# A change to a kernel

A Trainium2 kernel in Tile. Each change is traced through the code before it is run; then its result is given, and at the end why.

## The inputs

From the reference program:

~~~python
D_MODEL = 1024
BATCH = 1
SEQ = 1024
DEPTH = 2
GRID_W = 64
CTX_LEN = 256
N_EVEN = (DEPTH + 1) // 2
N_ODD = DEPTH // 2
EPS = 1e-6
ROPE_BASE = 10000.0
F32 = jnp.float32
S5_WIDTH = D_MODEL // 2
S5_GROUP = 16
S5_GROUPS = S5_WIDTH // S5_GROUP
S5_STATE = 64
MLA_HEADS = 8
MLA_NOPE = 64
MLA_ROPE = 32
MLA_V = 64
MLA_Q_RANK = D_MODEL // 4
MLA_KV_RANK = D_MODEL // 8
ATT_BLOCK = 128
EVEN_SIZES = (S5_WIDTH, MLA_Q_RANK, MLA_KV_RANK, MLA_ROPE)
EVEN_IN = sum(EVEN_SIZES)
EVEN_MIX = S5_WIDTH + MLA_HEADS * MLA_V
RET_HEADS = 4
RET_DK = 128
RET_DV = 128
RET_CHUNK = 128
RET_QK = RET_HEADS * RET_DK
RET_VW = RET_HEADS * RET_DV
RET_DECAY_OFFSETS = (0.0, 0.5)
HG_HEADS = 4
HG_DK = 128
HG_DV = 128
HG_CHUNK = 64
HG_QK = HG_HEADS * HG_DK
HG_VW = HG_HEADS * HG_DV
ODD_SIZES = (RET_QK, RET_QK, RET_VW, RET_VW, HG_QK, HG_QK, HG_QK, HG_VW, HG_VW)
ODD_IN = sum(ODD_SIZES)
ODD_MIX = RET_VW + HG_VW
D_FF = -(-8 * D_MODEL // (3 * 256)) * 256
~~~

The reference program's inputs, by name, type and shape:

~~~text
x: float32 [1, 1024, 1024]
c: float32 [1, 1024]
ctx: float32 [1, 256, 1024]
c_ctx: float32 [1024]
w_mod: float32 [2, 1024, 6144]
b_mod: float32 [2, 6144]
norm1_g: float32 [2, 1024]
norm2_g: float32 [2, 1024]
ffn_w1: float32 [2, 1024, 2816]
ffn_w3: float32 [2, 1024, 2816]
ffn_w2: float32 [2, 2816, 1024]
w_in_even: float32 [1, 1024, 928]
w_out_even: float32 [1, 1024, 1024]
s5_a_re: float32 [1, 2, 32, 64]
s5_a_im: float32 [1, 2, 32, 64]
s5_log_dt: float32 [1, 2, 32]
s5_b_re: float32 [1, 2, 32, 64, 16]
s5_b_im: float32 [1, 2, 32, 64, 16]
s5_c_re: float32 [1, 2, 32, 16, 64]
s5_c_im: float32 [1, 2, 32, 16, 64]
s5_d: float32 [1, 512]
s5_w_glu: float32 [1, 512, 512]
mla_q_norm: float32 [1, 256]
mla_w_uq: float32 [1, 256, 768]
mla_kv_norm: float32 [1, 128]
mla_w_ukv: float32 [1, 128, 1024]
w_in_odd: float32 [1, 1024, 4608]
w_out_odd: float32 [1, 1024, 1024]
ret_gn: float32 [1, 512]
hg_lb_logits: float32 [2, 512]
hg_gn: float32 [1, 512]
final_norm: float32 [1024]
~~~

## The kernel

This version passes the check below. Parts that the changes do not touch are left out, as marked.

~~~python
import itertools
import math
import types
import concourse.bass as bass
import concourse.tile as tile
from concourse import mybir
F32 = mybir.dt.float32
F32R = mybir.dt.float32r
I32 = mybir.dt.int32
AF = mybir.ActivationFunctionType
ALU = mybir.AluOpType
AX = mybir.AxisListType
PSUM = bass.MemoryType.PSUM
DRAM = bass.MemoryType.DRAM
P = 128
D = 1024
KT = D // P
CTX = 256
LAT = 1024
T = CTX + LAT
# ... lines 21 to 25 left out
SEGS = ((0, 256, 1), (256, 512, 0), (768, 512, 0))
HALF = (640, 512)
HSEGS = (((0, 384, 0), (384, 256, 0)), ((0, 384, 0), (384, 256, 1)))
QSEGS = ((0, 0, 384, 256), (0, 384, 256, 640), (1, 0, 384, 896), (1, 384, 256, 0))
NCH = T // 8
def build(tc, a):
    nc = tc.nc
    V, S, G, PE, Q = nc.vector, nc.scalar, nc.gpsimd, nc.tensor, nc.sync
    SC = 96.0 ** -0.5
    def tt(e, out, in0, in1, op):
        return e.tensor_tensor(out=out, in0=in0, in1=in1, op=op)
    def stt(out, in0, scalar, in1, op0, op1):
        return V.scalar_tensor_tensor(out=out, in0=in0, scalar=scalar, in1=in1, op0=op0, op1=op1)
    con = tc.alloc_tile_pool(name="con", bufs=1)
    big = tc.alloc_tile_pool(name="big", bufs=1)
    xpool = [None]
    def xa_tile(shape, dt, name):
        if xpool[0] is not None:
            xpool[0].release()
        xpool[0] = tc.alloc_tile_pool(name="xa_" + name, bufs=1, side="right", reuse_waits="tile")
        return xpool[0].tile(shape, dt, name=name)
    dram = tc.alloc_tile_pool(name="dram", bufs=1, space=DRAM)
    ident = con.tile([P, P], F32, name="ident")
    Q.dma_start(out=ident, in_=a["ident"])
    cols = con.tile([P, 64], F32, name="cols")
    Q.dma_start(out=cols, in_=a["cols"])
# ... lines 52 to 60 left out
    Q.dma_start(out=bmod, in_=a["bmod"])
    mod = con.tile([P, 2, 6, 2, KT], F32, name="mod")
# ... lines 63 to 68 left out
    Q.dma_start(out=cin, in_=a["cin"])
    cst = con.tile([P, KT, 32], F32, name="cst")
    V.memset(cst, 0.0)
    S.activation(out=cst[:, :, 0:2], in_=cin, func=AF.Silu)
# ... lines 73 to 76 left out
    S.activation(out=lb[:, 1:3], in_=lb[:, 1:3], func=AF.Exp)
    tt(V, lb[:, 2], lb[:, 1], lb[:, 2], ALU.add)
    V.reciprocal(out=lb[:, 2], in_=lb[:, 2])
    tt(V, lb[:, 0], lb[:, 1], lb[:, 2], ALU.mult)
    V.tensor_scalar(out=lb[:, 1], in0=lb[:, 0], scalar1=-1.0, scalar2=1.0, op0=ALU.mult, op1=ALU.add)
    def mod_done(l, part, ps, pp):
        sb = con.tile([P, 256], F32, name="modsb", tag="msb")
        S.copy(out=sb, in_=ps)
# ... lines 85 to 95 left out
        ps = []
# ... lines 97 to 132 left out
    def rsqrt(out, src, n, scale=1.0):
        v = con.tile([P, 8], F32, name="rsv", tag="rsv", bufs=2)[:, :n]
        V.tensor_scalar(out=v, in0=src, scalar1=scale, scalar2=EPS, op0=ALU.mult, op1=ALU.add)
        tt(G, out, v, nhalf[:, :n], ALU.pow)
    def rstd_col(acc, n, width, pp, tag="aux", bufs=1):
# ... lines 138 to 144 left out
    def rstd_bc(rs, n, pp, tag="aux", bufs=1):
        pr = pp.tile([P, 512], F32, name="prow", tag=tag, bufs=bufs)
# ... lines 147 to 151 left out
    def split(e_hi, hi, lo, src):
        if e_hi is S:
            S.copy(out=hi, in_=src)
        else:
            e_hi.tensor_copy(out=hi, in_=src)
        tt(V, lo, src, hi.bitcast(F32), ALU.subtract)
    def norm_parts(x, pr, l, ps_, pa, hi, lo, wp, seg, tag="sq", bufs=3, width=512):
        t0, n, m = seg
# ... lines 160 to 178 left out
    def norm_apply(x, pr, l, ps_, pa, hi, lo, wp, seg, tag="sq", bufs=2, width=512):
# ... lines 180 to 187 left out
        PE.matmul(ps, wh, xh, start=start, stop=False)
        PE.matmul(ps, wh, xl, start=False, stop=False)
        PE.matmul(ps, wl, xh, start=False, stop=stop)
# ... lines 191 to 193 left out
        return V.tensor_scalar(out=out, in0=in0, scalar1=s1, scalar2=s2, op0=op0, op1=op1)
# ... lines 195 to 220 left out
        are, aim = prm[:, 0], prm[:, 1]
        dt, w1, w2, w3, mag = [new() for _ in range(5)]
# ... lines 223 to 252 left out
        V.reciprocal(out=den, in_=den)
# ... lines 254 to 275 left out
        V.tensor_copy(out=L12[:, 1, 1], in_=pwi[:, 8])
# ... lines 277 to 318 left out
        Q.dma_start(out=m_d[:, d, :, g0:g0 + 4].rearrange("p i g j k -> p i (g j k)"), in_=bm)
# ... lines 320 to 345 left out
        Q.dma_start(out=dk, in_=a["s5_mask"])
# ... lines 347 to 362 left out
    sa = tc.alloc_tile_pool(name="s5a", bufs=1, side="right", reuse_waits="tile")
    pp = tc.alloc_tile_pool(name="p1", bufs=1, reuse_waits="tile", space=PSUM)
    wp = tc.alloc_tile_pool(name="w1", bufs=1, reuse_waits="tile")
    prm = sa.tile([P, 3, 32], F32, name="prm")
    Q.dma_start(out=prm, in_=a["s5_a"])
# ... lines 368 to 375 left out
        t0, n, m = seg
        Q.dma_start(out=x[:, :, t0:t0 + n], in_=a["xT"][:, :, t0:t0 + n])
    early = wp.tile([P, 5120], F32, name="early", tag="early")
    ring = itertools.cycle([early[:, D * i:D * i + D] for i in range(4)])
    us = itertools.cycle([early[:, 4096 + 512 * i:4608 + 512 * i] for i in range(2)])
    def wev(src, raws=None):
        wh = wp.tile([P, KT, P], F32R, name="wh", tag="wh", bufs=3)
        wl = wp.tile([P, KT, P], F32R, name="wl", tag="wl", bufs=3)
# ... lines 384 to 386 left out
        for i, raw in enumerate(raws):
# ... lines 388 to 394 left out
    def wev_all(src, raws=None):
# ... lines 396 to 399 left out
        def __init__(self, seg):
            self.seg, self.k = seg, 0
            self.acc = xpool[0].tile([P, 512], F32, name="acc", bufs=2)
# ... lines 403 to 413 left out
        def col(self):
            return rstd_col(self.acc, self.seg[1], 0, pp, "pt")
    def mm_k(ps, w, seg, k):
        t0, n, m = seg
        mm3(ps, w[0][:, k, :], w[1][:, k, :], hh[:, k, t0:t0 + n], hl[:, k, t0:t0 + n], k == 0, k == KT - 1)
    def proj_mm(w, seg):
        ps = pp.tile([P, 512], F32, name="psmm", tag="mm", bufs=3)[:, :seg[1]]
# ... lines 421 to 424 left out
        t0, n, m = seg
        uS = next(us)[:, :n].rearrange("p (s n) -> p s n", s=8)
        S.copy(out=uS.rearrange("p s n -> p n s")[:, :, ::-1], in_=ps.rearrange("p (n s) -> p n s", s=8))
        Q.dma_start(out=u_d[:, i, :, t0 // 8:(t0 + n) // 8].rearrange("s c n -> c s n"), in_=uS)
# ... lines 429 to 431 left out
        for _ in range(n):
# ... lines 433 to 436 left out
        for _ in range(n):
# ... lines 438 to 441 left out
        t0, n, m = seg
# ... lines 443 to 471 left out
        st = [Stats(seg) for seg in SEGS[:2]]
# ... lines 473 to 479 left out
        pr = rstd_bc(rs, CTX, pp)
# ... lines 481 to 495 left out
        Q.dma_start(out=bcb[:, :, 0:512], in_=a["s5_bc"][:, 0:2].rearrange("p f g k -> p f (g k)"))
        Q.dma_start(out=bcc[:, :, 0:512], in_=a["s5_bc"][:, 2:4].rearrange("p f g k -> p f (g k)"))
# ... lines 498 to 509 left out
        pr = rstd_bc(rs, 512, pp)
        fm(2)
        rs, prev = three(w, SEGS[1], pr, prev, st[2].col, lambda k: st[2].step(2 if k == 0 else 1 if k < 7 else 0))
        pr = rstd_bc(rs, 512, pp)
        fm(4)
        _, prev = three(w, SEGS[2], pr, prev, None, lambda k: None)
# ... lines 516 to 522 left out
    sb = tc.alloc_tile_pool(name="s5b", bufs=1, side="right", reuse_waits="tile")
    xpool[0] = None
# ... lines 525 to 529 left out
        for _ in range(n):
# ... lines 531 to 533 left out
    def raw():
        return sb.tile([P, KT, P], F32, name="wraw", tag="raw", bufs=3)
# ... lines 536 to 543 left out
        Q.dma_start(out=ug[16 * s:16 * s + 16], in_=u_d[s].rearrange("t (g k) n -> k (t g) n", k=16))
    Q.dma_start(out=ug_d, in_=ug)
    s5q(2)
    def lat_norm(seg):
        t0, n, m = seg
# ... lines 549 to 561 left out
    ws = [wev_all(a["w_even"][4 + i], [raw()]) for i in range(3)]
# ... lines 563 to 569 left out
    Q.dma_start(out=rope, in_=a["rope_m"])
    wkr = wp.tile([P, KT, 2, 64], F32R, name="wkr", tag="wh", bufs=3)
    rw = raw()[:, :, 0:64]
    Q.dma_start(out=rw, in_=a["w_kr"])
    split(S, wkr[:, :, 0], wkr[:, :, 1], rw)
    for (t0, n, m) in SEGS:
        ps = pp.tile([P, 512], F32, name="psmm", tag="mm", bufs=3)
# ... lines 577 to 583 left out
        S.copy(out=kt2[0:64, :n], in_=ps[64:128, :n])
# ... lines 585 to 590 left out
        S.copy(out=kt2[0:32, :n].bitcast(F32R), in_=kt1[0:32, :n])
        tt(V, kt1[0:32, :n], kt1[0:32, :n], kt2[0:32, :n], ALU.subtract)
        Q.dma_start(out=kr_d[0, :, tsl], in_=kt2[0:32, :n])
        Q.dma_start(out=kr_d[1, :, tsl], in_=kt1[0:32, :n])
# ... lines 595 to 599 left out
    for (src, th, tl) in ((a["w_uk"], ukh, ukl), (a["w_uv"], uvh, uvl)):
        rw = t512("wraw")
        Q.dma_start(out=rw, in_=src.rearrange("p h c -> p (h c)"))
# ... lines 603 to 608 left out
        Q.dma_start(out=ml[:, :gn], in_=min_d[:, d, g0:g0 + gn])
# ... lines 610 to 621 left out
    for j, (t0, n, m) in enumerate(SEGS):
# ... lines 623 to 628 left out
    Q.dma_start(out=wq, in_=a["w_uqr"])
# ... lines 630 to 632 left out
        for (t0, n, m) in SEGS:
# ... lines 634 to 662 left out
    def attention(wp, pp):
# ... lines 664 to 672 left out
        wx = [wp.tile([P, D], F32R, name=f"wx{i}") for i in range(4)]
# ... lines 674 to 687 left out
        def steps(n):
            for _ in range(n):
                i = next(scan, None)
                if i is not None:
                    s5_step(i)
        def w_unit(p):
            raw = wp.tile([P, 2, P], F32, name="wqr", tag="mo", bufs=2)
# ... lines 695 to 704 left out
        def q_unit(p, s):
            t0, n, m = SEGS[s]
            tsl = slice(t0, t0 + n)
            wh, wl = wqs[p % 2][:, 0], wqs[p % 2][:, 1]
# ... lines 709 to 719 left out
        def block(p, s, b):
            B = types.SimpleNamespace(p=p, s=s, b=b, ctx=s == 0, pt=[None] * 4, ph={})
            B.nk = 2 if B.ctx else 10
            B.st = wp.tile([P, 4, 4], F32, name="st", bufs=3)
# ... lines 724 to 739 left out
        def s_exp(B, j, sp):
            pt = wp.tile([P, T], F32, name="pt", bufs=8)
            for i, ps in enumerate(sp):
                if B.ctx:
                    o, st, dd = pt[:, i * CTX:(i + 1) * CTX], B.st[:, i, 3:4], den[:, B.p, i // 2, 8 + i % 2, 0:1]
                    B.pt[i] = o
                else:
                    o, st = pt[:, 512 * i:min(512 * i + 512, T)], B.st[:, j, 3:4]
# ... lines 748 to 774 left out
            of = wp.tile([P, 512], F32, name="of", bufs=2)
# ... lines 776 to 783 left out
        def o_load(*ps):
            if not flat:
                flat.extend(big.tile([P, KT * T], F32R, name=n, tag=t) for n, t in (("mh", "H1"), ("ml", "H0")))
# ... lines 787 to 839 left out
        def r_out(p0, p1):
            n = 20 * (p1 - p0)
            pr = pp.tile([P, 512], F32, name="pr", tag="S", bufs=4)[:, :P]
# ... lines 843 to 847 left out
        def y_load(i):
            ys.append(wp.tile([P, 8, NCH], F32, name="ys", tag="kb", bufs=4))
            Q.dma_start(out=ys[i].rearrange("p t n -> p (t n)"), in_=y_d[i])
        def y_gelu(i):
            yg.append(wp.tile([P, T], F32, name="yg", tag="pt", bufs=8))
            S.activation(out=yg[i].rearrange("p (n t) -> p t n", t=8), in_=ys[i], func=AF.Gelu_apprx_tanh)
        def y_split(i):
            tag, n = (("kb", 4), ("pt", 8))[i // 2]
            yh.append(wp.tile([P, T], F32R, name="yh", tag=tag, bufs=n))
            yl.append(wp.tile([P, T], F32R, name="yl", tag=tag, bufs=n))
# ... lines 858 to 866 left out
        slots = [(None, [(q_unit, 0, 1)])]
# ... lines 868 to 888 left out
        slots = slots[::-1]
        n = 0
        while slots or cq or px or pc or pd:
# ... lines 892 to 896 left out
            pair = cq.pop(0) if cq and (n > 5) else None
# ... lines 898 to 946 left out
        return yg, yh, yl, wx, [wp.tile([P, w], F32, name=n, bufs=2)[:, :512] for n, w in (("of", 512), ("mo", 576))]
# ... lines 948 to 953 left out
    wp = tc.alloc_tile_pool(name="w2b", bufs=1, reuse_waits="tile")
    pp = tc.alloc_tile_pool(name="p2b", bufs=1, reuse_waits="tile", space=PSUM)
    flat = []
    with tc.manual_schedule():
        yg, yh, yl, wx, sgs = attention(wp, pp)
# ... lines 959 to 965 left out
    xpool[0] = tc.alloc_tile_pool(name="nrm", bufs=1, side="right", reuse_waits="tile")
# ... lines 967 to 973 left out
        Q.dma_start(out=r0[j], in_=a["w_oe"][0, :, 4 * j:4 * j + 4])
    for i in range(4):
# ... lines 976 to 980 left out
        raw = wp.tile([P, 4, P], F32, name="wgr", tag="t2k", bufs=6)
        Q.dma_start(out=raw, in_=a["w_glu"][i])
        wh = wp.tile([P, 4, P], F32R, name="wgh", tag="t2k", bufs=6)
        wl = wp.tile([P, 4, P], F32R, name="wgl", tag="t2k", bufs=6)
        split(S, wh, wl, raw)
        for (hf, c0, n, t0) in QSEGS:
# ... lines 987 to 996 left out
    for t0, n, m in HSEGS[0]:
        pre.append(pp.tile([P, 512], F32, name="pso", tag="S", bufs=4))
# ... lines 999 to 1003 left out
    def wunit(src, rp=None):
        raw = rp.tile([P, KT, P], F32, name="fraw", bufs=4) if rp else ww.tile([P, KT, P], F32, name="wraw", tag="wr", bufs=2)
        Q.dma_start(out=raw, in_=src)
        wh = ww.tile([P, KT, P], F32R, name="wh", tag="wh", bufs=2)
        wl = ww.tile([P, KT, P], F32R, name="wl", tag="wl", bufs=2)
        split(S, wh, wl, raw)
        return wh, wl
    def two(n, l):
        xa_tile([P, 1], F32, "x%d" % l)
        return [xpool[0].tile([P, KT, n], F32, name=f"x{i}") for i in range(2)]
    class Acc:
        def __init__(self, pool, segs, pre=""):
            self.acc = [pool.tile([P, n], F32, name=f"acc{pre}{i}") for i, (t0, n, m) in enumerate(segs)]
            self.segs, self.rs = segs, [None] * len(segs)
        def add(self, i, xd, d, pool, e=G):
            t0, n, m = self.segs[i]
            src, acc = xd[:, t0:t0 + n], self.acc[i]
            if d == 0:
                S.activation(out=acc, in_=src, func=AF.Square)
            else:
                sq = pool.tile([P, XW], F32, name="sq", tag="pu", bufs=PUB)[:, :n]
                S.activation(out=sq, in_=src, func=AF.Square)
                tt(e, acc, acc, sq, ALU.add)
        def col(self, i, pp):
            self.rs[i] = rstd_col(self.acc[i], self.segs[i][1], 0, pp)
        def bc(self, i, pp):
            return rstd_bc(self.rs[i], self.segs[i][1], pp)
    MIXK = (4, 5, 6, 7, 0, 1, 2, 3)
    def out_proj(l, x, load, w, hi, lo, segs, acc, pool, pp, order, pre=(), late=None, rp=None, save=None):
        ws = [None] * len(pre)
        for d in range(KT):
            done = d < len(pre)
            while len(ws) < min(d + 2, KT):
                ws.append(wunit(w[len(ws)], rp if len(ws) > len(pre) + 1 else None))
            if not done:
                wh, wl = ws[d]
            load(d)
            if late and d == 2:
                late()
            for i, (t0, n, m) in enumerate(segs):
                tsl = slice(t0, t0 + n)
                if done:
                    ps = pre[d][i]
                else:
                    ps = pp.tile([P, 512], F32, name="pso", tag="p", bufs=6)
# ... lines 1049 to 1055 stand in the diff
        for i, (t0, n, m) in enumerate(segs):
            if i == 0:
                Q.dma_start(out=save, in_=x)
            acc.col(i, pp)
            pr = acc.bc(i, pp)
            for k in range(KT):
                h = x[:, k, t0:t0 + n]
                stt(h, h, mod[:, l, pa, m, k:k + 1], pr, ALU.mult, ALU.mult)
                S.activation(out=h, in_=h, func=AF.Identity, bias=mod[:, l, ps_, m, k:k + 1])
            yield
            yield
    def combos(x, nh, ops, xs):
        b11, b12 = x[:, 0:4, 0:nh], x[:, 0:4, nh:2 * nh]
        b21, b22 = x[:, 4:8, 0:nh], x[:, 4:8, nh:2 * nh]
        kk = [slice(0, 2), slice(2, 4)]
        def cut(i, src):
            for k in kk:
                split(S, ops[i][0][:, k], ops[i][1][:, k], src[:, k])
        def sub(out, in0, in1):
            for k in kk:
                tt(G, out[:, k], in0[:, k], in1[:, k], ALU.subtract)
        sub(b12, b12, b11)
        yield
        cut(0, b11)
        cut(1, b12)
        sub(b12, b22, b12)
        cut(2, b12)
        sub(b11, b12, b11)
        cut(3, b22)
        sub(b12, b21, b12)
        cut(4, b11)
        cut(5, b21)
        cut(6, b12)
        Q.dma_start(out=x, in_=xs)
        yield
    class Ffn:
        def __init__(self, l, nh, segs, ops, ring, pool, rpool, pp, fill=lambda raw: iter(())):
            self.l, self.nh, self.segs, self.ops, self.ring, self.pool, self.pp = l, nh, segs, ops, ring, pool, pp
            self.pend, self.rpool, self.tpool = None, rpool, pool
            self.fill = fill(self.raw)
            self.pre = [self.raws("ffn_w1", 0), self.raws("ffn_w3", 0)]
        def wsplit(self, src, s0=0):
# ... lines 1098 to 1101 left out
        def raw(self, src):
            r = self.rpool.tile([P, KT, P], F32, name="fraw", bufs=4)
            Q.dma_start(out=r if len(src.shape) == 3 else r.rearrange("p k c -> p (k c)"), in_=src)
            return r
        def raws(self, n, j):
            return [self.raw(a[n][self.l, 2 * j + i]) for i in range(2)]
        def wset(self, n, j):
            r1, r2 = self.pre.pop(0) if self.pre else self.raws(n, j)
            a11, a12, a21, a22 = r1[:, 0:4], r1[:, 4:8], r2[:, 0:4], r2[:, 4:8]
            s = [self.pool.tile([P, 4, P], F32, name="fsum", bufs=2) for _ in range(2)]
            w = [self.wsplit(a11)]
            tt(G, s[0], a21, a22, ALU.add)
            w.append(self.wsplit(s[0]))
            tt(G, s[1], s[0], a11, ALU.subtract)
            w.append(self.wsplit(s[1]))
            tt(G, s[0], a12, s[1], ALU.subtract)
            w.append(self.wsplit(s[0]))
            tt(G, a21, a11, a21, ALU.subtract)
            w.append(self.wsplit(a21))
            w.append(self.wsplit(a12))
            w.append(self.wsplit(a22))
            return w
        def ps(self):
            return self.pp.tile([P, 512], F32, name="psf", tag="p", bufs=6)
        def tmp(self):
            return self.tpool.tile([P, XW], F32, name="pu", tag="pu", bufs=PUB)[:, :self.nh]
        def seven(self, w, o, done, order=range(7)):
            nh = self.nh
            A, B, C = [self.ps()[:, :nh] for _ in range(3)]
            def prod(ps, i, start):
                (wh, wl), (xh, xl) = w[i], self.ops[i]
                for k in range(4):
                    mm = [(wh, xh), (wh, xl), (wl, xh)]
                    for j, (u, v) in enumerate(mm):
                        PE.matmul(ps, u[:, k], v[:, k], start=start and k == 0 and j == 0, stop=(k == 3 and j == 2),
                                  skip_group_check=True)
            p1, p5, u2, u3 = [self.tmp() for _ in range(4)]
            def step(i):
                if i == 0:
                    prod(A, 0, True)
                    S.copy(out=p1, in_=A)
                elif i == 1:
                    prod(C, 1, True)
                    S.copy(out=p5, in_=C)
                elif i == 2:
                    prod(B, 2, True)
                    tt(V, u2, p1, B, ALU.add)
                elif i == 3:
                    prod(C, 3, False)
                    tt(V, o[0], u2, C, ALU.add)
                    done(1, o[0])
                elif i == 4:
                    prod(B, 4, False)
                    tt(V, u3, p1, B, ALU.add)
                    tt(G, o[2], u3, p5, ALU.add)
                    done(3, o[2])
                elif i == 5:
                    prod(A, 5, False)
                    done(0, A)
                else:
                    prod(B, 6, False)
                    tt(V, o[1], p1, B, ALU.add)
                    done(2, o[1])
            for i in order:
                step(i)
        def pair(self, j):
            nh = self.nh
            s = self.pool.tile([P, 4, nh], F32, name="s")
            c = self.pool.tile([P, 3, nh], F32, name="c")
            g = [self.pool.tile([P, 4, nh], F32R, name=n) for n in ("gh", "gl")]
            self.seven(self.wset("ffn_w1", j), [s[:, i] for i in (1, 2, 3)],
                       lambda i, v: S.activation(out=s[:, i], in_=v, func=AF.Silu))
            self.w2()
            if 0 < j < NF // 2 - 1:
                next(self.fill, None)
            def gate(i, v):
                tt(G if i and j < NF // 2 - 1 else V, s[:, i], s[:, i], v, ALU.mult)
                split(S, g[0][:, i], g[1][:, i], s[:, i])
            self.seven(self.wset("ffn_w3", j), [c[:, i] for i in range(3)], gate)
            g = [v.rearrange("p (f t) n -> p f (t n)", f=2) for v in g]
            self.pend = j, g
        def w2_load(self):
            j, g = self.pend
            r = [self.raw(a["ffn_w2"][self.l, (2 * j + i) * P:(2 * j + i + 1) * P]) for i in range(2)]
            return [[self.wsplit(r[i][:, 4 * h:4 * h + 4]) for i in range(2)] for h in range(2)]
        def w2_units(self, w, units):
            g, x = self.pend[1], self.x
            ps = [self.ps() for _ in units]
            for f in range(2):
                for u, (i, d) in enumerate(units):
                    t0, n, m = self.p_segs[i]
                    wh, wl = w[d // 4][f]
                    mm3(ps[u][:, :n], wh[:, d % 4], wl[:, d % 4], g[0][:, f, t0:t0 + n], g[1][:, f, t0:t0 + n],
                        f == 0, f == 1)
            for u, (i, d) in enumerate(units):
                t0, n, m = self.p_segs[i]
                xd = x[:, d, t0:t0 + n]
                stt(xd, ps[u][:, :n], mod[:, self.l, 5, m, d:d + 1], xd, ALU.mult, ALU.add)
# ... lines 1200 to 1204 left out
                for u in us[first:]:
                    self.w2_units(w, [u])
            self.pend = None
        def run(self, p, x, mid):
            self.x, self.p_segs = x, self.segs[p]
            for j in range(NF // 2):
# ... lines 1211 to 1218 stand in the diff
            if i not in self.w:
                r1, r2 = self.r
                a11, a12, a21, a22 = r1[:, 0:4], r1[:, 4:8], r2[:, 0:4], r2[:, 4:8]
                if i == 1:
                    src = self.f.fsum()
# ... lines 1224 to 1230 stand in the diff
                    src = self.s[0]
                    tt(G, src, a12, self.s[1], ALU.subtract)
                elif i == 4:
                    src = a21
                    tt(G, src, a11, a21, ALU.subtract)
                else:
                    src = {0: a11, 5: a12, 6: a22}[i]
                o = next(self.f.ring)
                o = [o[:, 512 * i:512 * i + 512].rearrange("p (k c) -> p k c", c=P) for i in range(2)]
                split(S, o[0], o[1], src)
                self.w[i] = o
            return self.w[i]
    class Gate:
        def __init__(self, l, nh, ops, ring, raw):
            self.l, self.nh, self.ops, self.ring, self.rawt = l, nh, ops, ring, raw
            self.pre = []
            self.pre = [[self.raw(a[n][l, i]) for i in range(2)] for n in ("ffn_w1", "ffn_w3")]
        def pools(self, spool, tpool, pp):
            self.spool, self.tpool, self.pp = spool, tpool, pp
        def raw(self, src):
            r = self.rawt()
            Q.dma_start(out=r if len(src.shape) == 3 else r.rearrange("p k c -> p (k c)"), in_=src)
# ... lines 1253 to 1260 stand in the diff
                if n not in st:
                    st[n] = self.pp.tile([P, 512], F32, name="psf", tag="p", bufs=6)[:, :nh]
                return st[n]
            def tmp(n):
                st[n] = self.spool.tile([P, nh], F32, name="pu", bufs=3)
                return st[n]
            def prod(n, i, start):
                (wh, wl), (xh, xl) = w.get(i), self.ops[i]
                for k in range(4):
                    for j, (u, v) in enumerate([(wh, xh), (wh, xl), (wl, xh)]):
                        PE.matmul(ps(n), u[:, k], v[:, k], start=start and k == 0 and j == 0, stop=(k == 3 and j == 2),
                                  skip_group_check=True)
                return st[n]
            def step(i):
                if i == 0:
                    v = prod("A", 0, True)
                    S.copy(out=tmp("p1"), in_=v)
                elif i == 1:
                    v = prod("C", 1, True)
                    S.copy(out=tmp("p5"), in_=v)
                elif i == 2:
                    tt(V, o[0], st["p1"], prod("B", 2, True), ALU.add)
                elif i == 3:
                    tt(V, o[0], o[0], prod("C", 3, False), ALU.add)
                    done(1, o[0])
                elif i == 4:
                    tt(V, o[2], st["p1"], prod("B", 4, False), ALU.add)
                    tt(G, o[2], o[2], st["p5"], ALU.add)
                    done(3, o[2])
                elif i == 5:
                    done(0, prod("A", 5, False))
                else:
# ... lines 1293 to 1299 stand in the diff
            c = []
            def gate(i, v):
                tt(V, s[:, i], s[:, i], v, ALU.mult)
                have.add(i)
                if i == 3:
                    store(3, b22)
                if i in (1, 3) and {1, 3} <= have:
                    tt(G, c[3], b22, b12, ALU.subtract)
# ... lines 1308 to 1351 stand in the diff
            q, c = {0: (0, 0), 5: (1, 0), 6: (1, 512)}[i]
# ... lines 1353 to 1374 stand in the diff
        v = [t[:, i:i + n] for t, t0, t1 in parts for i in range(t0, t1 - n + 1, n)]
        return v[:c]
    def stats(acc, segs, x, pool):
        for d in range(0, KT, 2):
            for d in (d, d + 1):
                for i in range(len(segs)):
                    acc.add(i, x[:, d], d, pool)
            yield
    def mix2(*v):
        return [x for y in zip(*v) for x in y]
    XW, PUB = 384, 5
    x_d = dram.tile([P, KT, T], F32, name="x_d")
    xs_d = dram.tile([2, P, KT, HALF[0]], F32, name="xs_d")
    x = two(HALF[0], 2)
    wf = tc.alloc_tile_pool(name="w5", bufs=1, reuse_waits="tile")
    pp = tc.alloc_tile_pool(name="p5", bufs=1, reuse_waits="tile", space=PSUM)
    opx = wf.tile([P, 7680], F32R, name="opx")
    accs = [Acc(xpool[0], HSEGS[0])]
    fr = tc.alloc_tile_pool(name="fr", bufs=1, side="right", reuse_waits="tile")
    for _ in range(4):
        fr.tile([P, KT, P], F32, name="fraw", bufs=4)
    v = slots([(opx, 0, 7680), (flat[0], 0, 5120), (flat[1], 0, 5120)], 1280, 14)
    ops = [[v[2 * i + j].rearrange("p (k t) -> p k t", k=4) for j in range(2)] for i in range(7)]
    rs = mix2(*[slots([(f, 5120, 10240)], 1024, 5) for f in flat])
    ww = tc.alloc_tile_pool(name="ww", bufs=1, reuse_waits="tile")
    for p in range(2):
        if p:
            accs.append(Acc(xpool[0], HSEGS[p]))
        def load(d):
            if p == 0:
                Q.dma_start(out=x[0][:, d], in_=a["xT"][:, d, CTX:CTX + HALF[0]])
            else:
                Q.dma_start(out=x[1][:, d, 0:384], in_=a["xT"][:, d, CTX + HALF[0]:T])
                Q.dma_start(out=x[1][:, d, 384:], in_=a["xT"][:, d, 0:CTX])
        out_proj(0, x[p], load, a["w_oe"], mh[p], ml[p], HSEGS[p], accs[p], ww, pp, OK, () if p else [pre])
        if p == 0:
            for _ in itertools.chain(prep(0, 3, 4, x[0], accs[0], HSEGS[0], xs_d[0], pp), combos(x[0], 320, ops, xs_d[0])):
                pass
    ww.release()
    wp = tc.alloc_tile_pool(name="w5b", bufs=1, reuse_waits="tile")
# ... lines 1415 to 1420 left out
    acc = Acc(xpool[0], HSEGS[0])
# ... lines 1422 to 1424 left out
    f.ring = iter(rs[6:])
    w2 = f.w2_load()
    for k in range(KT):
        S.copy(out=hh[0][:, k], in_=x[0][:, k])
        tt(G if k % 2 else V, hl[0][:, k], x[0][:, k], hh[0][:, k].bitcast(F32), ALU.subtract)
    acc = Acc(xpool[0], HSEGS[1])
    with tc.manual_schedule(engines={PE.engine}):
# ... lines 1432 to 1439 left out
        pr = acc.bc(0, pp)
    norm_apply(x[1], pr, 1, 0, 1, hh[1], hl[1], wp, HSEGS[1][0], "pu", PUB, XW)
    Q.dma_start(out=x_d[:, :, HALF[0]:], in_=x[1])
# ... lines 1443 to 1446 left out
    ww = tc.alloc_tile_pool(name="ww", bufs=1, reuse_waits="tile")
    with tc.tile_pool(name="w6b", bufs=1, reuse_waits="tile") as wp, tc.tile_pool(name="p6b", bufs=2, reuse_waits="tile", space=PSUM) as pp:
# ... lines 1449 to 1466 left out
        with tc.manual_schedule(engines={PE.engine}):
# ... lines 1468 to 1478 left out
        Q.dma_start(out=hmf, in_=a["hg_mask"])
# ... lines 1480 to 1622 left out
        for h in range(4):
# ... lines 1624 to 1657 left out
            if h == 3:
                flat = [big.tile([P, KT * T], F32R, name="mix", tag=t) for t in ("H1", "H0")]
# ... lines 1660 to 1710 left out
    XW, PUB = 512, 5
    LH = ((0, 512, 0),)
    xpool[0].release()
    hold = tc.alloc_tile_pool(name="hold", bufs=1, side="right", reuse_waits="tile")
# ... lines 1715 to 1717 left out
    xpool[0] = tc.alloc_tile_pool(name="x8", bufs=1, side="right", reuse_waits="tile")
    x = [xpool[0].tile([P, KT, 512], F32, name=f"x{i}") for i in range(2)]
    wp = tc.alloc_tile_pool(name="w8", bufs=1, reuse_waits="tile")
    pp = tc.alloc_tile_pool(name="p8", bufs=1, reuse_waits="tile", space=PSUM)
# ... lines 1722 to 1724 left out
    pairs = [(part(opx, 0), part(opx, 1)), (part(flat[0], 0), part(flat[1], 0)), (part(flat[0], 1), part(flat[1], 1)),
             (part(flat[0], 4), part(flat[1], 4)), (part(flat[0], 2), part(flat[1], 2)), (part(opx, 2), part(opx, 3)),
             (part(flat[0], 3), part(flat[1], 3))]
    ops = [[v.rearrange("p (k t) -> p k t", k=4) for v in hl_] for hl_ in pairs]
# ... lines 1729 to 1732 left out
    kk = [slice(0, 2), slice(2, 4)]
    def cut(i, src):
        for k in kk:
            split(S, ops[i][0][:, k], ops[i][1][:, k], src[:, k])
    def sub(out, in0, in1):
        for e, k in zip((V, G), kk):
            tt(e, out[:, k], in0[:, k], in1[:, k], ALU.subtract)
    def normed(p, pr, ks):
        for k in ks:
            h = x[p][:, k]
            stt(h, h, mod[:, 1, 4, 0, k:k + 1], pr, ALU.mult, ALU.mult)
            S.activation(out=h, in_=h, func=AF.Identity, bias=mod[:, 1, 3, 0, k:k + 1])
    b11, b12, b21, b22 = x[0][:, 0:4], x[1][:, 0:4], x[0][:, 4:8], x[1][:, 4:8]
    g_d = dram.tile([7, NF // 2, P, 512], F32, name="g_d")
    fraw = lambda: hold.tile([P, KT, P], F32, name="fraw", bufs=4)
    slots8 = []
    first = [part(flat[i], 4)[:, c:c + 1024] for i in range(2) for c in (0, 1024)]
    for p in range(2):
        acc = Acc(hold, LH)
        out_proj(1, x[p], lambda d: Q.dma_start(out=x[p][:, d], in_=x_d[:, d, 512 * p:512 * p + 512]),
                 a["w_oo"], mh[p], ml[p], LH, acc, wp, pp, MIXK, () if p else [[v] for v in pre], None if p else mix_b, hold,
                 lambda d: Q.dma_start(out=xs_d[p, :, d, 0:512], in_=x[p][:, d]))
        if p == 0:
            acc.col(0, pp)
            normed(0, acc.bc(0, pp), range(KT))
# ... lines 1758 to 1809 stand in the diff
        h, l = v[:, 0:512], v[:, 512:1024]
        Q.dma_start(out=l.bitcast(F32), in_=g_d[i, j])
        split(S, h, l, l.bitcast(F32))
        return h, l
    def mms(o, w, xx, b, t0, n, first, last):
        (wh, wl), (h, l) = [v[:, P * b:P * b + P] for v in w], [v[:, t0:t0 + n] for v in xx]
        PE.matmul(o, wh, h, start=first, stop=False, skip_group_check=True)
        PE.matmul(o, wh, l, start=False, stop=False, skip_group_check=True)
        PE.matmul(o, wl, h, start=False, stop=last, skip_group_check=True)
    accs = [hold.tile([P, 512], F32, name=n) for n in ("acc0", "sum1")]
    def put(o, d, t0, n):
        xk = xo[:, d, t0:t0 + n]
        stt(xk, o, mod[:, 1, 5, 0, d:d + 1], xk, ALU.mult, ALU.add)
    def stat(d, t0, n, e=G):
        xk = xo[:, d, t0:t0 + n]
# ... lines 1825 to 1827 left out
        else:
            sq = fsum()[:, :n]
            S.activation(out=sq, in_=xk, func=AF.Square)
            tt(e, acc, acc, sq, ALU.add)
    def col(t0, n):
        return rstd_col(accs[t0 // 512][:, t0 % 512:t0 % 512 + n], n, 0, pp, "o", 8)
    def scale(t0, n, rs):
        pr = rstd_bc(rs, n, pp, "o", 8)
        prs = fsum()[:, :n]
        S.copy(out=prs, in_=pr)
        for k in (5, 0, 6, 1, 7, 2, 3, 4):
            xk = xo[:, k, t0:t0 + n]
            if k > 4:
                tt(G, xk, xk, prs, ALU.mult)
                S.activation(out=xk, in_=xk, func=AF.Copy, scale=fng[:, k:k + 1])
            else:
                stt(xk, xk, fng[:, k:k + 1], pr, ALU.mult, ALU.mult)
# ... lines 1845 to 1861 stand in the diff
                if i == 6 and j == 1:
                    rs = col(512, 512)
                if i == 6 and j == 3:
                    scale(512, 512, rs)
            for t0, n in ((0, 256), (256, 256)) if i == 6 else ((0, 512),):
# ... lines 1867 to 1874 stand in the diff
                        stat(4 + b, t0, n, V if t0 else G)
                        if t0 and b == 1:
                            rs = col(0, 256)
                        if t0 and b == 3:
                            scale(0, 256, rs)
        scale(256, 256, col(256, 256))
    pp.release()
    xb.release()
    wr.release()
    hold.release()
    finish(con, big, dram)
def finish(*pools):
    for p in reversed(pools):
        p.release()
def _rope(dim):
    import numpy as np
    rows = LAT // 64
    r, col = np.meshgrid(np.arange(rows, dtype=np.float32), np.arange(64, dtype=np.float32), indexing="ij")
    quarter = dim // 4
    inv = np.float32(10000.0) ** (-np.arange(quarter, dtype=np.float32) / np.float32(quarter))
    ang = np.concatenate([r.reshape(-1, 1) * inv, col.reshape(-1, 1) * inv], axis=-1).astype(np.float32)
    return np.cos(ang).T.astype(np.float32), np.sin(ang).T.astype(np.float32)
# ... lines 1897 to 1933 left out
def _lay(inp):
# ... lines 1935 to 1957 left out
    wr = np.stack([wq[..., 64:], wq[..., 64 + sw]], 3).reshape(2, P, 2, 4, 2, 32)
# ... lines 1959 to 1996 left out
~~~

## The check

Each version is built for the chip and then run in the instruction-level simulator with its race detector on. The run must end, and the outputs must be finite and agree with the reference within bounds. A version can fail by a data race, a semaphore race, a deadlock, NaN or inf, wrong values, a read of memory that it has not written, or a refusal by the build. The simulator fills memory that was never written with NaN and refuses most reads of bytes that still belong to an earlier tile. Tile gives a tile its slot at its first write; tiles of one tag take their slots in the order in which the code first writes them, while other ready work may be reordered; a deadlock over slots is found when the kernel is built.

## Change 1, to the kernel above

~~~diff
--- before.py
+++ after.py
@@ -1049,7 +1049,7 @@
                     for k in order:
                         mm3(ps[:, :n], wh[:, k], wl[:, k], hi[:, k, tsl], lo[:, k, tsl], k == order[0], k == order[-1])
                 stt(x[:, d, tsl], ps[:, :n], mod[:, l, 2, m, d:d + 1], x[:, d, tsl], ALU.mult, ALU.add)
-                acc.add(i, x[:, d], d, pool)
+                acc.add(i, x[:, d], d, pool, V if d == KT - 1 else G)
             if save:
                 save(d)
     def prep(l, ps_, pa, x, acc, segs, save, pp):
@@ -1211,8 +1211,8 @@
                 self.pair(j)
                 next(mid, None)
     class WSet:
-        def __init__(self, f, n, j):
-            self.f, self.s = f, []
+        def __init__(self, f, n, j, place=False):
+            self.f, self.s, self.place = f, [], place
             self.r = f.pre.pop(0) if f.pre else [f.raw(a[n][f.l, 2 * j + i]) for i in range(2)]
             self.w = {}
         def get(self, i):
@@ -1224,7 +1224,7 @@
                     tt(G, src, a21, a22, ALU.add)
                     self.s.append(src)
                 elif i == 2:
-                    src = self.f.fsum()
+                    src = self.s[0] if self.place else self.f.fsum()
                     tt(G, src, self.s[0], a11, ALU.subtract)
                     self.s.append(src)
                 elif i == 3:
@@ -1253,8 +1253,8 @@
             return r
         def fsum(self):
             return self.spool.tile([P, 4, P], F32, name="fsum", bufs=2)
-        def wset(self, n, j):
-            return WSet(self, n, j)
+        def wset(self, n, j, place=False):
+            return WSet(self, n, j, place)
         def seven(self, w, o, done):
             nh, st = self.nh, {}
             def ps(n):
@@ -1262,7 +1262,7 @@
                     st[n] = self.pp.tile([P, 512], F32, name="psf", tag="p", bufs=6)[:, :nh]
                 return st[n]
             def tmp(n):
-                st[n] = self.spool.tile([P, nh], F32, name="pu", bufs=3)
+                st[n] = self.spool.tile([P, nh], F32, name="pu", bufs=4)
                 return st[n]
             def prod(n, i, start):
                 (wh, wl), (xh, xl) = w.get(i), self.ops[i]
@@ -1293,7 +1293,7 @@
                     tt(V, o[1], st["p1"], prod("B", 6, False), ALU.add)
                     done(2, o[1])
             return step
-        def pair(self, j, store, head=None, mid=None):
+        def steps(self, store, ws):
             nh, have = self.nh, set()
             s = self.spool.tile([P, 4, nh], F32, name="s", bufs=1)
             b11, b12, b21, b22 = [s[:, n] for n in range(4)]
@@ -1308,44 +1308,39 @@
                     store(4, c[3])
                 if i == 0:
                     store(0, b11)
-                if i < 2 or i == 3:
-                    if {0, 1, 3} <= have:
-                        tt(G, b12, b12, b11, ALU.subtract)
-                        store(1, b12)
-                        tt(G, c[4], c[3], b11, ALU.add)
-                        store(2, c[4])
-                else:
+                if i == 2:
                     store(5, b21)
                     tt(G, c[3], b21, c[4], ALU.subtract)
                     store(6, c[3])
+                elif {0, 1, 3} <= have:
+                    tt(G, b12, b12, b11, ALU.subtract)
+                    store(1, b12)
+                    tt(G, c[4], c[3], b11, ALU.add)
+                    store(2, c[4])
             def silu(i, v):
                 S.activation(out=s[:, i], in_=v, func=AF.Silu)
-            args = ([s[:, i] for i in (1, 2, 3)], silu), (c, gate)
-            st = [self.seven(w, *v) for w, v in zip(head, args)] if head else []
-            for t in st:
-                t(0)
-                t(5)
-            if head:
-                yield
-            ct = self.tpool.tile([P, 5, nh], F32, name="c")
-            c.extend(ct[:, i] for i in range(5))
-            for n, v in zip(("ffn_w1", "ffn_w3"), args):
-                w = None if head else self.wset(n, j)
-                t = st.pop(0) if head else self.seven(w, *v)
-                for i in range(0 if head else 7):
-                    w.get(i)
-                for i in (1, 2, 3, 4, 6) if head else range(7):
-                    t(i)
-                if mid and n == "ffn_w1":
+            def late():
+                ct = self.tpool.tile([P, 5, nh], F32, name="c")
+                c.extend(ct[:, i] for i in range(5))
+            return self.seven(ws[0], [s[:, i] for i in (1, 2, 3)], silu), self.seven(ws[1], c, gate), late
+        def pair(self, j, store, ws=(None, None), mid=None):
+            ws = [w or self.wset(n, j) for n, w in zip(("ffn_w1", "ffn_w3"), ws)]
+            t1, t3, late = self.steps(store, ws)
+            late()
+            for u in range(2):
+                for i in range(7):
+                    ws[u].get(i)
+                for i in range(7):
+                    (t1, t3)[u](i)
+                if mid and u == 0:
                     mid()
-            yield
     W2_ORDER = (0, 5, 1, 3, 2, 4, 6)
-    def w2_op(l, i, j, raw, fsum, slot, t_d):
+    def w2_op(l, i, j, raw, fsum, slot, stash):
         wh, wl = slot[:, 0:512], slot[:, 512:1024]
         w = a["ffn_w2"][l, 2 * j * P:(2 * j + 2) * P].rearrange("(f p) c -> p f c", p=P)
+        t = stash and stash[:, 512 * j:512 * j + 512]
         if i == 2:
-            Q.dma_start(out=wl.bitcast(F32), in_=t_d[1, j])
-            split(S, wh, wl, wl.bitcast(F32))
+            split(S, wh, wl, t)
             return wh, wl
         r = raw().rearrange("p (f k) c -> p f (k c)", f=2)
         if i in (0, 5, 6):
@@ -1353,22 +1348,18 @@
             Q.dma_start(out=r[:, 0], in_=w[:, q, c:c + 512])
             src = r[:, 0]
         elif i == 1:
-            src = fsum()
             Q.dma_start(out=r, in_=w[:, :, 512:])
-            tt(G, src, r[:, 0], r[:, 1], ALU.add)
-            Q.dma_start(out=t_d[0, j], in_=src)
+            tt(G, t, r[:, 0], r[:, 1], ALU.add)
+            src = t
         elif i == 4:
             src = fsum()
             Q.dma_start(out=r.rearrange("p f c -> p (f c)"), in_=w[:, 0])
             tt(G, src, r[:, 0], r[:, 1], ALU.subtract)
         else:
-            src, s = raw().rearrange("p (f k) c -> p f (k c)", f=2)[:, 0], fsum()
-            Q.dma_start(out=r[:, 1], in_=t_d[0, j])
-            Q.dma_start(out=r[:, 0], in_=w[:, 0, 0:512])
-            Q.dma_start(out=src, in_=w[:, 1, 0:512])
-            tt(G, s, r[:, 1], r[:, 0], ALU.subtract)
-            Q.dma_start(out=t_d[1, j], in_=s)
-            tt(G, src, src, s, ALU.subtract)
+            Q.dma_start(out=r, in_=w[:, :, 0:512])
+            tt(G, t, t, r[:, 0], ALU.subtract)
+            src = r[:, 1]
+            tt(G, src, src, t, ALU.subtract)
         split(S, wh, wl, src)
         return wh, wl
     def slots(parts, n, c):
@@ -1758,52 +1749,111 @@
             cut(0, b11)
             cut(5, b21)
     f = Gate(1, 512, ops, itertools.chain(first, (v for v in iter(lambda: next(slots8[0]), None))), fraw)
-    w1, w3 = [f.wset(n, 0) for n in ("ffn_w1", "ffn_w3")]
+    w1, w3 = [f.wset(n, 0, True) for n in ("ffn_w1", "ffn_w3")]
     for w in (w1, w3):
         for i in (0, 5):
             w.get(i)
     wp.release()
     ww.release()
     wr = tc.alloc_tile_pool(name="wr8", bufs=1, reuse_waits="tile")
+    for _ in range(2):
+        wr.tile([P, 4, P], F32, name="fsum", bufs=2)
     ring = [wr.tile([P, 1024], F32R, name=f"ring{i}") for i in range(4)]
-    for n, w, b in (("fsum", 512, 2), ("s", 2048, 1), ("pu", 512, 3)):
+    for n, w, b in (("s", 2048, 1), ("pu", 512, 4)):
         for _ in range(b):
             wr.tile([P, w], F32, name=n, bufs=b)
     f.pools(wr, None, pp)
+    slots8.append(itertools.cycle(ring))
     store = lambda j: lambda i, v: Q.dma_start(out=g_d[i, j], in_=v)
-    pair0 = f.pair(0, store(0), (w1, w3))
-    next(pair0)
-    acc.col(0, pp)
-    pr = acc.bc(0, pp)
-    normed(1, pr, range(4))
-    sub(b12, b12, b11)
-    cut(1, b12)
-    normed(1, pr, range(4, KT))
-    sub(b12, b22, b12)
-    cut(2, b12)
-    sub(b11, b12, b11)
-    cut(3, b22)
-    sub(b12, b21, b12)
-    cut(4, b11)
-    cut(6, b12)
-    xpool[0].release()
-    f8 = tc.alloc_tile_pool(name="f8", bufs=1, side="right", reuse_waits="tile")
-    ring2 = [f8.tile([P, 1024], F32R, name=f"ring2{i}") for i in range(5)]
-    slots8.append(itertools.cycle(ring + ring2))
-    f.tpool = f8
-    next(pair0)
+    t1, t3, late = f.steps(store(0), (w1, w3))
+    sh = lambda k: mod[:, 1, 3, 0, k:k + 1]
+    def nrm(k):
+        stt(x[1][:, k], x[1][:, k], mod[:, 1, 4, 0, k:k + 1], pr, ALU.mult, ALU.mult)
+    def bias(k):
+        S.activation(out=x[1][:, k], in_=x[1][:, k], func=AF.Identity, bias=sh(k))
+    def cutk(i, src, u, e=V):
+        h, l, v = ops[i][0][:, kk[u]], ops[i][1][:, kk[u]], src[:, kk[u]]
+        S.copy(out=h, in_=v)
+        return lambda: tt(e, l, v, h.bitcast(F32), ALU.subtract)
+    def subk(out, in0, in1):
+        for e, k in zip((V, G), kk):
+            tt(e, out[:, k], in0[:, k], in1[:, k], ALU.subtract)
+    w1.get(1)
+    with tc.manual_schedule(engines={e.engine for e in (PE, V, S, G)}):
+        t1(0)
+        acc.col(0, pp)
+        t1(5)
+        pr = acc.bc(0, pp)
+        t3(0)
+        lo = []
+        for k in range(4):
+            nrm(k)
+            stt(b12[:, k], b12[:, k], sh(k), b11[:, k], ALU.add, ALU.subtract)
+            if k % 2:
+                lo.append(cutk(1, b12, k // 2))
+            if k == 2:
+                lo.pop()()
+        nrm(4)
+        lo.pop()()
+        bias(4)
+        t3(5)
+        w3.get(1)
+        t1(1)
+        for k in (5, 6, 7):
+            nrm(k)
+            bias(k)
+        t3(1)
+        w1.get(2)
+        subk(b12, b22, b12)
+        lo = [cutk(2, b12, u) for u in range(2)]
+        for v in lo:
+            v()
+        w3.get(2)
+        t1(2)
+        lo = [cutk(3, b22, u, (V, G)[u]) for u in range(2)]
+        for v in lo:
+            v()
+        subk(b11, b12, b11)
+        w1.get(3)
+        late_ = [cutk(4, b11, u, (V, G)[u]) for u in range(2)]
+        w3.get(3)
+        for v in late_:
+            v()
+        subk(b12, b21, b12)
+        lo = [cutk(6, b12, u, (V, G)[u]) for u in range(2)]
+        t1(3)
+        w1.get(4)
+        for v in lo:
+            v()
+        xpool[0].release()
+        f8 = tc.alloc_tile_pool(name="f8", bufs=1, side="right", reuse_waits="tile")
+        ring2 = [f8.tile([P, 1024], F32R, name=f"ring2{i}") for i in range(5)]
+        f.tpool = f8
+        late()
+        t3(2)
+        t3(3)
+        w3.get(4)
+        t1(4)
+        w1.get(6)
+        t3(4)
+        w3.get(6)
+        slots8[0] = itertools.cycle(ring2 + ring)
+        n1 = f.wset("ffn_w1", 1)
+        for i in range(5):
+            n1.get(i)
+        t1(6)
+        t3(6)
     for j in range(1, NF // 2):
-        next(f.pair(j, store(j)))
+        f.pair(j, store(j), (n1 if j == 1 else None, None))
     f8.release()
-    slots8[0] = itertools.cycle(ring + [v[:, c:c + 1024] for v in pairs[6] for c in (0, 1024)])
     pp.release()
     xb = tc.alloc_tile_pool(name="xb", bufs=1, side="right", reuse_waits="tile")
     xo = xb.tile([P, KT, LAT], F32, name="xo")
-    for t in range(2):
-        Q.dma_start(out=xo[:, :, 512 * t:512 * t + 512], in_=xs_d[t, :, :, 0:512])
     pp = tc.alloc_tile_pool(name="p9", bufs=1, reuse_waits="tile", space=PSUM)
     bank = lambda: pp.tile([P, 512], F32, name="pso", tag="o", bufs=8)
-    xslots = itertools.cycle([v[:, c:c + 1024] for hl_ in pairs[:6] for v in hl_ for c in (0, 1024)])
+    xslots = itertools.cycle([v[:, c:c + 1024] for i in (0, 5) for v in pairs[i] for c in (0, 1024)])
+    wslots = [itertools.cycle(ring + [v[:, c:c + 1024] for i in (3, 1, 2) for v in pairs[i] for c in (0, 1024)])]
+    p1s = wr.tile([P, 4, 512], F32, name="s", bufs=1)
     fsum = lambda: wr.tile([P, 4, P], F32, name="fsum", bufs=2).rearrange("p k c -> p (k c)")
     def x_op(i, j):
         v = next(xslots)
@@ -1845,17 +1895,26 @@
         for k in range(0, KT, 2):
             Q.dma_start(out=a["out"][:, k:k + 2, t0:t0 + n], in_=xo[:, k:k + 2, t0:t0 + n])
     NJ, NT = NF // 2, 3
-    t_d = dram.tile([2, NJ, P, 512], F32, name="t_d")
-    DEST = {0: (1, 2, 3), 5: (0,), 1: (3,), 3: (1,), 2: (1,), 4: (3,), 6: (2,)}
+    DEST = {5: 0, 1: 3, 3: 1, 2: 1, 4: 3, 6: 2}
     DONE = {5: (0, 0), 2: (0, 512), 4: (4, 512)}
-    with tc.manual_schedule(engines={PE.engine}):
+    stash = None
+    with tc.manual_schedule(engines={PE.engine, Q.engine}):
         for i in W2_ORDER:
             if i in (0, 1, 2):
                 ps = [bank() for _ in range(4)]
+            if i == 1:
+                stash = big.tile([P, KT * T], F32, name="stash", tag="H0")
+                wslots[0] = itertools.cycle(ring + [flat[0][:, c:c + 1024] for c in range(0, 10240, 1024)])
             new, end = i in (0, 1, 2), i in (5, 3, 6)
+            u = DEST.get(i, 0)
             wx = [None] * NJ
             for j in range(NJ):
-                wx[j] = w2_op(1, i, j, fraw, fsum, next(slots8[0]), t_d), x_op(i, j)
+                wx[j] = w2_op(1, i, j, fraw, fsum, next(wslots[0]), stash), x_op(i, j)
+                if i in (0, 5, 1, 3) and j % 2 and j < 8:
+                    q, d = divmod({0: 0, 5: 3, 1: 1, 3: 2}[i], 2)
+                    d = 4 * q + j // 2
+                    t = {0: 0, 5: 1, 1: 1, 3: 0}[i]
+                    Q.dma_start(out=xo[:, d, 512 * t:512 * t + 512], in_=xs_d[t, :, d, 0:512])
                 if j < NJ - NT:
                     for b in range(4):
                         mms(ps[b], *wx[j], b, 0, 512, new and j == 0, False)
@@ -1867,8 +1926,13 @@
                 for b in range(4):
                     for j in range(NJ - NT, NJ):
                         mms(ps[b][:, t0:t0 + n], *wx[j], b, t0, n, False, end and j == NJ - 1)
-                    for u in DEST[i]:
-                        put(ps[b][:, t0:t0 + n], 4 * (u // 2) + b, 512 * (u % 2) + t0, n)
+                    if i == 0:
+                        S.copy(out=p1s[:, b], in_=ps[b])
+                        continue
+                    put(ps[b][:, t0:t0 + n], 4 * (u // 2) + b, 512 * (u % 2) + t0, n)
+                    if i in (1, 3, 2):
+                        q = {1: 3, 3: 2, 2: 1}[i]
+                        put(p1s[:, b], 4 * (q // 2) + b, 512 * (q % 2), 512)
                     if i in DONE:
                         stat(DONE[i][0] + b, DONE[i][1], 512)
                     if i == 6:
~~~

### Trace

1. Hunks in order.
- a. `out_proj`: the last `acc.add` runs on V instead of G.
- b. `WSet`: `place` flag; `get(2)` writes into `s[0]` in place of a new `fsum` tile.
- c. `Gate.wset` passes `place`; tag `pu` goes from 3 to 4 buffers.
- d. `pair` splits into `steps` and `pair`; `gate` branches are reordered; `c` is allocated in `late`.
- e. `w2_op`: DRAM `t_d` is replaced by the SBUF `stash`, 512 columns per `j`.
- f. Pair 0: `place=True`, `wr` layout reordered, `slots8` starts as `cycle(ring)`, a manual schedule on PE, V, S, G interleaves the norm, the cuts, `t1`, `t3` and `n1`.
- g. W2 stage: new `xslots`, `wslots`, `p1s` (tag `s`), `stash` (tag `H0`), split `xo` loads, new `DEST`, Q joins the manual schedule.

2. Hunks a and d. V adding two SBUF tiles is legal. The `gate` calls come as 0 (`t3(5)`), 1 (`t3(3)`), 3 (`t3(4)`), 2 (`t3(6)`), so `{0, 1, 3} <= have` first holds at i=3 and writes `c[4]` before i=2 reads it. In `pair` the order is 1, 3, 0, 2 and it fires at i=0. Each branch fires once.

3. Hunk b. Does the in-place form keep the values? `get(1)`: `s[0] = a21+a22`, split. `get(2)` with `place`: `s[0] -= a11`, and `s[1]` is the same tile, split. `get(3)`: `s[0] = a12 - s[1]`, elementwise in place. Values match. `w1.get(1)` and `w3.get(1)` hold the two `fsum` slots; their last readers are the `get(3)` splits, long before `n1.get(1)` and `n1.get(2)` need them.

4. Weight slots in pair 0. `first` has 4 views: w1.0, w1.5, w3.0, w3.5. Then `cycle(ring)`:
- w1.1 to ring0, w3.1 to ring1; `t1(1)`, `t3(1)` read them.
- w1.2 to ring2, w3.2 to ring3; `t1(2)` reads ring2.
- w1.3 to ring0, w3.3 to ring1, both after their readers; `t1(3)` reads ring0.
- w1.4 to ring2, after `t1(2)`; `t3(2)` reads ring3, `t3(3)` ring1.
- w3.4 to ring3, `t1(4)` reads ring2; w1.6 to ring0; `t3(4)`; w3.6 to ring1.
- `n1.get(0..4)` fill `ring2[0..4]`; `t1(6)`, `t3(6)` then read ring0 and ring1.
- In `pair(1)`, `n1.get(5)`, `get(6)` take ring0, ring1 after those reads. Seven weights per set in a cycle of nine never wrap onto an unread one.

No weight is overwritten early.

5. Operands in pair 0. `b12` becomes `(nrm + sh) - b11`, the old value. `lo` gets an entry at k=1, popped at k=2, and one at k=3, popped after `nrm(4)`. `ops[1]` is complete before `t1(1)`, `ops[2]` before `t1(2)`, `ops[3]` before `t1(3)`. The deferred lambdas for `ops[4]` read `b11`, unmodified after `subk(b11, b12, b11)`. `ops[6]` lows precede `xpool[0].release()`. `cutk(4, ...)` and the `first` views: `first` is part 4, which is `pairs[3]`, that is `ops[3]`. `cutk(3, b22, ...)` overwrites it after `t1(0)`, `t1(5)`, `t3(0)`, `t3(5)` have all been issued, so the ordering is a tracked write after read.

6. Buffer counts in pair 0. `pu`: p1 and p5 of `t1` and `t3` make four live tiles against `bufs=4`. PSUM tag `p`, 6 buffers: A1, A3, C1, C3, B1, B3 make six; the `aux` tag is separate. `fraw`, 4 buffers: w1 and w3 hold all four. `n1 = f.wset(...)` loads two more, which need two of the four raws released; the last reader of the w1 raws, `w1.get(6)`, precedes it. In `pair(1)` the w3 raws need two more released slots; the last read of the old raws is in `w3.get(6)`. No cycle arises. `c` is empty until `late()`, but `t3(0)`, `t3(5)`, `t3(1)` never index `o`, and gate i=0 does not touch `c`.

7. Space. `wr` grows by one `pu` tile, 2 KiB per partition. `p1s` and `stash` reuse tags of at least their size (8 KiB, 40 KiB). The total cannot be formed, since the pool lines are left out.

8. Tag `H0` and `stash`. `flat[1]` holds the single `H0` slot, so the first write of `stash` (`tt(G, t, r[:, 0], r[:, 1], ...)`, i=1, j=0) waits for the release of `flat[1]`, which depends on all its accessors. Does anything touch `flat[1]` afterwards? `xslots` uses `pairs[0]` and `pairs[5]`, both `opx`. The first `wslots` has 4 + 12 = 16 views, including `flat[1]` parts, used only for i=0 and 5. At i=1 it is replaced by `ring` plus `flat[0]` views. `ops` are no longer read. The last readers are i=5 matmuls, which precede i=1 on PE and need nothing from `stash`.

9. Slot wrap in W2. `D_FF` = 2816 gives 22 blocks of 128, so NJ = 11 (the definition of `NF` is left out); 11×512 = 5632 fits in 10240. `xslots` has 4 parts × 2 = 8 views. Matmuls are issued in the loop for j<8; j=8, 9, 10 are deferred and take three distinct views whose earlier matmuls were issued. The next i starts after the tail in program order. `wslots` cycles of 16 and 14 exceed 3 deferred entries. The i=5 to i=1 switch restarts at ring0 after the i=5 tail. The lines between `mms` and the tail are partly left out.

10. `stash` values. Order is 0, 5, 1, 3, 2. i=1: `t = w[0,512:] + w[1,512:]`, split. i=3: `r[:, 0] = w[0,0:512]`, `r[:, 1] = w[1,0:512]`; `t -= r[:, 0]` is the old `s`; `src = r[:, 1] - t` is the old result. i=2 splits `t`, the old `t_d[1, j]`. `t = stash and stash[...]` tests the truth of a tile once `stash` is set; the Trainium skill does not say how that evaluates, and no printed line makes it fail.

11. `xo` loads against first reads. j in 1, 3, 5, 7 gives `j // 2` = 0..3.
- i=0: q=0, t=0, block 0 (d 0-3, columns 0:512); first `put` in the i=5 tail.
- i=5: `divmod(3, 2)` gives q=1, t=1, block 3; first `put` at i=1.
- i=1: q=0, t=1, block 1; first `put` at i=3.
- i=3: q=1, t=0, block 2; first `put` is `p1s` at the i=3 tail, after the j loop.

Each block is loaded once before use. `xs_d[p, :, d, 0:512]` was written by `save`.

12. Sums per block. `p1s` copies product 0 before i=5 accumulates onto the same banks; the copy is a PSUM read ordered by Tile. Old: product 0 went to blocks 1, 2, 3. New: q=3 at i=1, q=2 at i=3, q=1 at i=2, the same three. For i=2 both `put` calls precede `stat(0+b, 512, 512)`; block 3 has `p1s` before its `stat` at i=4; block 2 before i=6. `p1s` waits only for the last pair's `s`.

13. Q in program order. Can a queued DMA wait on work that needs a later DMA? `x_op` loads wait on matmuls issued earlier. `fraw` loads wait on splits or G operations issued earlier, including the first `stash` write, which waits on i=5 matmuls whose loads are already issued. The `xo` loads wait on the `f8` release. The `out` stores wait on `scale`, earlier in program order. Every wait points backwards.

14. Weighing. No fault follows from the printed lines. Open risks are space (step 7) and the truth test (step 10). The riskiest new access is `stash` on tag `H0`, closed by `wslots[0] = itertools.cycle(ring + [flat[0]...])`, which ends all use of `flat[1]` at i=1. The forecast is a pass.

Verdict before the run: it passes the check (chance of passing: 69 in 100).

### Result

The version passed the check. It also gave the right result on a Trainium2 chip.

## Why change 1 passed

A near version deadlocked:

~~~text
DeadlockException: Deadlock detected!
Tile fraw_24984 (needed by I-24985, InstDMACopy from kernel.py::1252) is waiting for a slot of tag 'fraw' (without tag= or offset=, a tile's tag is its name) of pool 'hold' (bufs=4); all of that tag's slots are held by fraw_24674, fraw_24676, fraw_24678, fraw_24680.
Tile pu_24835 (needed by I-24836, InstTensorCopy from kernel.py::1280) is waiting for a slot of tag 'pu' (without tag= or offset=, a tile's tag is its name) of pool 'wr8' (bufs=3); all of that tag's slots are held by pu_24725, pu_24767, pu_24814.
If the tiles on a line above must be live at the same time, raise bufs= for their tag or give some of them another tag.
[cut]
~~~

From that version to this one:

~~~diff
--- before.py
+++ after.py
@@ -1263,5 +1263,5 @@
                 return st[n]
             def tmp(n):
-                st[n] = self.spool.tile([P, nh], F32, name="pu", bufs=3)
+                st[n] = self.spool.tile([P, nh], F32, name="pu", bufs=4)
                 return st[n]
             def prod(n, i, start):
@@ -1760,5 +1760,5 @@
         wr.tile([P, 4, P], F32, name="fsum", bufs=2)
     ring = [wr.tile([P, 1024], F32R, name=f"ring{i}") for i in range(4)]
-    for n, w, b in (("s", 2048, 1), ("pu", 512, 3)):
+    for n, w, b in (("s", 2048, 1), ("pu", 512, 4)):
         for _ in range(b):
             wr.tile([P, w], F32, name=n, bufs=b)
@@ -1822,4 +1822,8 @@
         subk(b12, b21, b12)
         lo = [cutk(6, b12, u, (V, G)[u]) for u in range(2)]
+        t1(3)
+        w1.get(4)
+        for v in lo:
+            v()
         xpool[0].release()
         f8 = tc.alloc_tile_pool(name="f8", bufs=1, side="right", reuse_waits="tile")
@@ -1828,10 +1832,6 @@
         late()
         t3(2)
-        t1(3)
-        w1.get(4)
         t3(3)
         w3.get(4)
-        for v in lo:
-            v()
         t1(4)
         w1.get(6)
~~~

The tightest place is tag `pu` in the manual schedule of pair 0. `t1(0)`, `t3(0)`, `t1(1)` and `t3(1)` each call `tmp` and write one tile: p1 and p5 of both sets. None is released soon: p5 is last read in step 4 (`tt(G, o[2], o[2], st["p5"], ALU.add)`) and p1 in step 6. Four tiles are therefore live before any is freed, and `bufs=4` in `tmp` and `("pu", 512, 4)` supply exactly four slots.

The rule comes from the message and the code: tiles of one tag that must be live together need as many slots. With `bufs=3`, `pu_24835` waits while `pu_24725`, `pu_24767` and `pu_24814` hold every slot. Line 1280 is `S.copy(out=tmp("p5"), in_=v)` and the fourth `pu` write is that of `t3(1)`, so the waiting tile is the p5 tile of `t3(1)`, whose copy precedes `t1(4)`, the earliest step that frees one, in the fixed order of the schedule. The `fraw` line is likely a consequence: `n1 = f.wset("ffn_w1", 1)` needs a raw whose last readers, in `get(4)` and `get(6)`, stand behind the stuck copy. The same `fraw` lines with `bufs=4` are in the passing kernel, where the copy proceeds and those readers run. The two versions also differ in the place of `t1(3)`, `w1.get(4)` and the `ops[6]` lows; these lines come after `t3(1)` in both and change no `pu` count, and the run does not show what that move does alone. Tile found the cycle while building, so no program resulted.

Earlier, the passing kernel ran only steps 0 and 5 of both sets together, so three slots sufficed.

The trace in hindsight. Step 6 decided it: four live `pu` tiles against `bufs=4`, the count that the near version's message confirms. One sentence is false: step 9 says that the lines between `mms` and the tail are partly left out, but the diff and the listing together print all of them. The result settles both open doubts: the space total of step 7 fits, and `t = stash and stash[...]` of step 10 builds and gives right values. Step 7 could not be summed from the printed lines; step 9 took NJ = 11 from `D_FF` with `NF` left out; step 5 took `part(flat[i], 4)` from an unprinted definition. Step 14 ranked `stash` on `H0` as the riskiest access, while the near version's run points to `pu`.

To carry over. When a change interleaves two step sequences that draw tiles from one tag under a manual schedule, count the tiles written before the first last-read of any of them, and compare that count with `bufs` at every place the tag is declared.
